# A change to a kernel

A Trainium2 kernel in raw Bass. Each change is traced through the code before it is run; then its result is given, and at the end why.

## The inputs

From the reference program:

~~~python
D_MODEL = 1024
BATCH = 1
SEQ = 256
DEPTH = 1
FOX_HEADS = 8
FOX_HEAD_DIM = 64
FOX_WIDTH = FOX_HEADS * FOX_HEAD_DIM
RET_HEADS = 4
RET_HEAD_DIM = 128
RET_WIDTH = RET_HEADS * RET_HEAD_DIM
MIX_WIDTH = FOX_WIDTH + RET_WIDTH
D_FF = 4 * D_MODEL
Q_BLOCK = 128
RET_CHUNK = 128
ROPE_BASE = 10000.0
EPS = 1e-6
N_MOD = 6
IN_COLS = 4 * FOX_WIDTH + FOX_HEADS + 4 * RET_WIDTH
DEPTH_2 = 2
NSA_HEADS = 8
NSA_KV_GROUPS = 2
NSA_HPG = NSA_HEADS // NSA_KV_GROUPS
NSA_HEAD_DIM = 64
NSA_WIDTH = NSA_HEADS * NSA_HEAD_DIM
NSA_KV_WIDTH = NSA_KV_GROUPS * NSA_HEAD_DIM
NSA_N_KV = 6
CMP_BLOCK = 32
CMP_STRIDE = 16
SEL_BLOCK = 64
SEL_TOP_N = 16
WINDOW = 512
NSA_QBLOCK = 64
POOL_WINDOWS = (2, 4, 8, 16)
POOL_GROUPS = len(POOL_WINDOWS)
POOL_WIDTH = D_MODEL - NSA_WIDTH
POOL_GROUP_DIM = POOL_WIDTH // POOL_GROUPS
A_IN = NSA_WIDTH + NSA_N_KV * NSA_KV_WIDTH + 3 * NSA_HEADS + POOL_WIDTH
GLA_HEADS = 4
GLA_KEY_WIDTH = D_MODEL // 2
GLA_VAL_WIDTH = D_MODEL
GLA_GATE_RANK = 16
def setup_inputs(seed=0):
    out = dict(first_inputs(seed))
    for name, value in second_inputs(seed + 1).items():
        if name != "x":
            out[name + "_2"] = value
    return out
def setup_inputs(seed=0):
    import zlib
    import numpy as np
    out = dict(_drawn_inputs(seed))
    spreads = {}
    factors = {'q_norm_gain': 8.0,
     'k_norm_gain': 8.0,
     'fox_out_gain': 8.0,
     'ret_out_gain': 7.239,
     'a_cmp_pos_2': 7.672,
     'a_cmp_b1_2': 54.69,
     'c_gate_b_2': 5.543}
    for name, (base, spread) in spreads.items():
        noise = np.random.default_rng([zlib.crc32(name.encode()), seed]).standard_normal(out[name].shape)
        drawn = base * np.exp(spread * noise) if base else spread * noise
        out[name] = __import__('jax').numpy.asarray(drawn.astype(out[name].dtype))
    for name, factor in factors.items():
        out[name] = (out[name] * factor).astype(out[name].dtype)
    return out
~~~

## The kernel

This version passes the check below. Parts that the changes do not touch are left out, as marked.

~~~python
from contextlib import ExitStack
import concourse.bass as bass
from concourse import mybir
F32 = mybir.dt.float32
F32R = mybir.dt.float32r
BF16 = mybir.dt.bfloat16
ACT = mybir.ActivationFunctionType
ALU = mybir.AluOpType
AX = mybir.AxisListType.X
P = 128
D = 1024
S = 256
NT = S // P
KC = D // P
FF = 4 * D
# ... lines 16 to 19 left out
TW = 1024
RAW = 6
SPL = 6
LEAD = 3
BLK = 4
KPT = 2
FFB = 256
MLP_STEPS = FF // FFB
MLP_TILES = 4 * MLP_STEPS
TURN = 6
# ... lines 30 to 36 left out
T_OUT = T_IN + BLK * len(W_IN)
T_MLP0 = T_OUT + 2 * BLK
# ... lines 39 to 71 left out
def raw_of(s):
    return W_AT[s]
# ... lines 74 to 130 left out
def block_program(nc, dram, out):
    with ExitStack() as ctx:
# ... lines 133 to 137 left out
        whi = sb("whi", [P, SPL, TW], F32R)
        wlo = sb("wlo", [P, SPL, TW], F32R)
        x = sb("x", [P, NT, D])
        hT = sb("hT", [P, KC, 2, S], F32R)
        hT_hi, hT_lo = hT[:, :, 0, :], hT[:, :, 1, :]
# ... lines 143 to 147 left out
        uhi = sb("uhi", [P, 2, 512], F32R)
        ulo = sb("ulo", [P, 2, 512], F32R)
        sc = sb("sc", [P, 2, 512])
        pr = sb("pr", [P, 2, 512])
        prT = sb("prT", [P, 2, 512])
# ... lines 153 to 185 left out
        AT = ctx.enter_context(nc.psum_tensor("AT", [P, 4, 512], F32))
        ident = cst[:, C_ID:C_ID + P]
        raw_full = [sem(f"raw_full{i}") for i in range(RAW)]
        hi_done = sem("hi_done")
        raw_done = sem("raw_done")
        w_used = sem("w_used")
# ... lines 192 to 221 left out
        up_out, uhi_done, ulo_done, usq, up_mm, up_tr = [sem(n) for n in (
            "up_out", "uhi_done", "ulo_done", "usq", "up_mm", "up_tr")]
        cross_out = sem("cross_out")
# ... lines 225 to 259 left out
        up_banks = lambda j: slice(0, 2) if j % 2 else slice(2, 4)
# ... lines 261 to 263 left out
        def rows_of(t):
            return slice(t * P, (t + 1) * P)
# ... lines 266 to 270 left out
        def split_dst(n, j):
            if n in (1, 7) and j == 0:
                return u4(uhi), u4(ulo)
            return hT_hi[:, 4 * j:4 * j + 4, :], hT_lo[:, 4 * j:4 * j + 4, :]
# ... lines 275 to 277 left out
        GLA_E = [(sc[:, 0, :], sc[:, 1, :], pr[:, 0, :]), (prT[:, 0, :], prT[:, 1, :], pr[:, 1, :])]
# ... lines 279 to 281 left out
        def _(sp):
            def slot_wait(r):
                if r >= RAW:
                    sp.wait_ge(raw_done, r - RAW + 1)
# ... lines 286 to 289 left out
            def fetch_w(s, src, view=None):
                fetch(raw_of(s), src, view)
                r = raw_of(s) + 1
# ... lines 293 to 295 left out
            def fetch_ada(r):
# ... lines 297 to 305 left out
                else:
                    rows = slice(n % KC * P, (n % KC + 1) * P)
                    col = ADA_ORDER[n // KC] * D
# ... lines 309 to 315 left out
            def fetch_out(w, s0, row0):
                q = 0
                for half in range(2):
                    for h in range(2):
                        for i in range(2):
                            fetch_w(s0 + q, *proj_tile(w, (row0 + 512 * half) % D + i * KPT * P, 512 * h))
                            q += 1
            w1_view = lambda d: d.rearrange("p (k n) -> p k n", k=4)
            def fetch_mlp(w1, w2, s0):
                at = lambda v, n: bass.ds(v, n) if not isinstance(v, int) else slice(v, v + n)
                def up(j, half):
                    src = w1[half * 512:(half + 1) * 512, at(j * FFB, FFB)]
                    return src.rearrange("(k p) n -> p k n", p=P), w1_view
                def down(j, f):
# ... lines 330 to 336 stand in the diff
                        for k, (src, view) in enumerate(steps(i * TURN + q)):
                            r = raw_of(s0 + 8 + 4 * q + k)
                            sp.wait_ge(raw_done, i * (4 * TURN) + (r - RAW + 1))
                            dst = raw_slot(r)
                            sp.dma_start(dst if view is None else view(dst), src).then_inc(raw_full[r % RAW], 16)
                for k, f in enumerate([up(15, 0), up(15, 1), down(13, 0), down(13, 1),
                                       down(14, 0), down(14, 1), down(15, 0), down(15, 1)]):
                    fetch_w(s0 + MLP_TILES - 8 + k, *f)
            for t in range(NT):
                sp.dma_start(x[:, t, :], dram["x"][0, rows_of(t), :]).then_inc(ld_x[t], 16)
            for r in range(4):
                fetch_ada(r)
            for q, (b, i) in enumerate(FIRST):
                fetch_w(T_IN + q, *proj_tile(dram["w_in"][0], i * KPT * P, W_IN[b]))
            for b, col in list(enumerate(W_IN))[FIRST_BLOCKS:]:
                fetch_block(dram["w_in"][0], T_IN + BLK * b, col)
            fetch_out(dram["w_out"][0], T_OUT, 0)
            fetch_mlp(dram["w_mlp_in"][0], dram["w_mlp_out"][0], T_MLP0)
            for b, (col, n) in enumerate(A_IN):
# ... lines 356 to 358 left out
            for b, col in enumerate(C_IN):
# ... lines 360 to 362 left out
            for t in range(NT):
                for j in range(2):
                    sp.wait_ge(src_ready, units(9) + 2 * t + j + 1)
                    sp.dma_start(out[0, rows_of(t), 512 * j:512 * (j + 1)],
# ... lines 367 to 369 left out
        def _(pool):
# ... lines 371 to 387 left out
            pool.wait_ge(h0_lo, KC)
# ... lines 389 to 456 left out
        def _(act):
# ... lines 458 to 463 left out
            def hi_to(s1):
                while nxt[0] <= s1:
                    s = nxt[0]
                    r = raw_of(s)
                    act.wait_ge(raw_full[r % RAW], raw_full_at(r))
                    if s >= SPL:
                        act.wait_ge(w_used, s - SPL + 1)
                    nc.scalar.activation(whi[:, s % SPL, :], raw_slot(r), ACT.Copy).then_inc(hi_done, 1)
                    nxt[0] += 1
            def tiles(s0, s1, after, first=()):
                for s in range(s0, s1):
                    if s - s0 not in first:
                        hi_to(s + LEAD)
                    for step in after.get(s - s0, ()):
                        step()
                    hi_to(s + LEAD)
            def quarter_hi(n, q):
                t, j = QUARTERS[n][q]
                act.wait_ge(tr_done, units(n) + q + 1)
                if n in T_LAST and in_hT(n, j):
                    act.wait_ge(w_used, T_LAST[n])
                nc.scalar.activation(split_dst(n, j)[0][:, :, rows_of(t)],
                                     tr_bank(n, t, j).rearrange("p (c s) -> p c s", c=4),
                                     ACT.Copy).then_inc(hThi_done, 1)
            def mod_row_out(n):
                for j in range(2):
                    act.wait_ge(mod_mm, 2 * n + 2)
                    i = ADA_ORDER[n]
                    nc.scalar.activation(acc[:, i * D + 512 * j:i * D + 512 * (j + 1)],
                                         AT[:, (0, 2, 0, 0, 0, 2)[n] + j, :], ACT.Copy).then_inc(mod_row, 1)
            def gate(z, e):
                return nc.scalar.activation(e, z, ACT.Sigmoid)
            def gate_table():
                gate(cst[:, C_ID:C_ID + 1], junk[:, :])
            def mlp(m, s0):
                j0 = m * MLP_STEPS
                def hi(k, i):
                    s, r = s0 + k, raw_of(s0 + k)
                    act.wait_ge(raw_full[r % RAW], i * (4 * TURN // RAW * 16) + raw_full_at(r))
                    act.wait_ge(w_used, i * (4 * TURN) + (s - SPL + 1))
                    nc.scalar.activation(whi[:, s % SPL, :], raw_slot(r), ACT.Copy).then_inc(hi_done, 1)
# ... lines 505 to 529 stand in the diff
                            hi(8 + 4 * q + k, i)
                        square_hi(2 + q, i)
                nxt[0] = s0 + MLP_TILES - 8
                hi_to(s0 + MLP_TILES - 7)
                square_hi(MLP_STEPS - 2)
                hi_to(s0 + MLP_TILES - 3)
                square_hi(MLP_STEPS - 1)
                hi_to(s0 + MLP_TILES - 1)
            act.dma_start(cvec[:, 0, :], dram["c"].rearrange("a (k p) -> p (a k)", p=P),
                          allow_slow_non_contiguous=True).then_inc(ld_c, 16)
            act.dma_start(cst[:, 0:C_MIX], dram["const_c"][:, 0:C_MIX]).then_inc(ld_cst, 16)
            act.wait_ge(acc_zero, 2)
            for w in range(2):
                act.dma_start(acc[0:1, 0:2 * D].rearrange("a (g w c) -> a g w c", g=BLK, w=2)[:, :, w, :],
# ... lines 544 to 550 left out
            for t in range(NT):
                act.wait_ge(rstd_ready, t + 1)
                nc.scalar.activation(proj[:, t, 0:D], x[:, t, :], ACT.Copy,
                                     scale=rstd[:, S_N1 + t:S_N1 + t + 1]).then_inc(xn_done, 1)
            for q in range(4):
                act.wait_ge(xt_tr, q + 1)
                nc.scalar.activation(xT[:, 4 * (q % 2):4 * (q % 2) + 4, rows_of(q // 2)],
                                     PJ[:, q, :].rearrange("p (c s) -> p c s", c=4), ACT.Copy).then_inc(xt_done, 1)
            act.wait_ge(xt_done, 4)
            def h_quarter(g):
                act.wait_ge(mod_mm, g + 1)
                c = 4 * g
                nc.scalar.activation(modc[:, c:c + 2], AT[:, 0, c:c + 2], ACT.Copy)
# ... lines 564 to 566 left out
                for k in (2 * g, 2 * g + 1):
                    c = 2 * g + k
                    how = dict(scale=modc[:, c + 2:c + 3], bias=modc[:, c:c + 1])
                    nc.scalar.activation(hT_hi[:, k, :], xT[:, k, :], ACT.Identity, **how).then_inc(h0_hi, 1)
                    if k >= 4:
                        act.wait_ge(h0_lo, k - 3)
                    nc.scalar.activation(pr[:, g % 2, S * (k % 2):S * (k % 2 + 1)], xT[:, k, :], ACT.Identity,
                                         **how).then_inc(h0_32, 1)
            hi_to(0)
            h_quarter(0)
            hi_to(2)
            nc.scalar.activation(identb[:, :], ident, ACT.Copy).then_inc(cast_done, 1)
            nc.scalar.activation(negb[:, :], cst[:, C_NEG:C_NEG + P], ACT.Copy).then_inc(cast_done, 1)
# ... lines 580 to 586 left out
            for g in range(1, BLK):
                hi_to(FIRST_BLOCKS * g + 1)
                h_quarter(g)
                hi_to(FIRST_BLOCKS * g + 2)
            act.wait_ge(ld_sm, 64)
            nc.scalar.activation(qkgain[:, 2:3], qkgain[:, 0:1], ACT.Copy, scale=0.125).then_inc(cast_done, 1)
            nc.scalar.activation(wsm2[:, :, 0:8], wsm[:, :, 0:8], ACT.Copy).then_inc(wsm_hi_done, 1)
            def ff_turned():
                act.wait_ge(ffT_mm, 1)
                nc.scalar.activation(lfT[:, :], AT[0:16, 0, 0:S], ACT.Copy).then_inc(ffT_done, 1)
# ... lines 597 to 600 left out
            def head_squares(b):
                act.wait_ge(w_used, T_IN + 10 + b)
# ... lines 603 to 606 left out
            def minus_cum():
                act.wait_ge(cum_mm, 1)
                act.wait_ge(acc_zero, 4)
                nc.scalar.activation(kT[64:72, :].rearrange("r (h s) -> r h s", h=8),
                                     AT[64:72, 1, 0:S].unsqueeze(1).broadcast_to([8, 8, S]), ACT.Copy,
                                     scale=-1.0).then_inc(cum_done, 1)
            def probs_out(n):
# ... lines 614 to 616 left out
                nc.scalar.activation(prT[:, n % 2, :], AT[:, 2, :], ACT.Copy).then_inc(at_trd, 1)
            def heads_out(f):
# ... lines 619 to 625 left out
                nc.scalar.activation(dst[:, 4 * j:4 * j + 4, rows_of(t)],
                                     AT[0:64, 2 + f % 2, :].rearrange("d (h s) -> d h s", h=4), ACT.Copy,
                                     scale=gain).then_inc(hd_done, 1)
            def block_out(pb, s_end, col, n=512, scale=1.0):
                act.wait_ge(w_used, s_end)
                for t in range(NT):
                    nc.scalar.activation(proj[:, t, col:col + n], bank(pb, t)[:, 0:n], ACT.Copy, scale=scale)\
# ... lines 633 to 648 left out
            def turned_out(f):
                t = f % 2
                act.wait_ge(rt_tr, f + 1)
                nc.scalar.activation(rows[:, f // 2, :].rearrange("d (h s) -> d h s", h=4)[:, :, rows_of(t)],
                                     AT[:, f % 2, :].rearrange("d (h s) -> d h s", h=4),
                                     ACT.Copy).then_inc(rt_done, 1)
# ... lines 655 to 661 left out
            def fox_gates():
                act.wait_ge(w_used, T_IN + 12)
                for t in range(NT):
                    gate(bank(2, t), proj[:, t, OG:OG + 512]).then_inc(bank_free[0], 1)
            def ret_gates():
                gate_table()
                act.wait_ge(w_used, T_IN + 32)
# ... lines 669 to 716 left out
            def keys_out():
                act.wait_ge(w_used, T_AIN + 4)
# ... lines 719 to 725 left out
            def nt_out(f, dst, n=64):
                act.wait_ge(nt_tr, f + 1)
                b = AT[0:n, 2 if f == 7 else 2 + f % 2, :]
                nc.scalar.activation(dst, b if len(dst.shape) == 2 else b.rearrange("d (h s) -> d h s", h=4),
                                     ACT.Copy).then_inc(nt_done, 1)
# ... lines 731 to 750 left out
            def cmp_out():
                act.wait_ge(ct_tr, 1)
                nc.scalar.activation(proj[0:HC, 0, PCT:PCT + S], AT[0:HC, 0, 0:S], ACT.Copy).then_inc(ct_done, 1)
            def u_out():
                act.wait_ge(w_used, T_AIN + 16)
                for t in range(NT):
                    nc.scalar.activation(proj[:, t, N_U:N_U + 512], bank(B_AIN + 3, t), ACT.Copy).then_inc(bank_free[1], 1)
            def means_out():
                for k in range(2):
                    act.wait_ge(pm_mm, k + 1)
                    nc.scalar.activation(proj[:, 1, RT_ + 512 * k:RT_ + 512 * (k + 1)], PJ[:, k, :],
                                         ACT.Copy).then_inc(pm_done, 1)
# ... lines 763 to 767 left out
            def nsa_hi(t):
                act.wait_ge(at_pv, PV_DONE[1][t])
                act.wait_ge(cv_mm, 1)
                act.wait_ge(w_used, T_AOUT)
                nc.scalar.activation(hT_hi[:, 0:4, rows_of(t)], AT[:, NSA_O[t], :].rearrange("p (c s) -> p c s", c=4),
                                     ACT.Copy).then_inc(on_hi, 1)
# ... lines 774 to 799 left out
            nc.scalar.activation(wsm2[:, :, 0:16], wsm[:, :, :], ACT.Copy).then_inc(wsm_hi_done, 1)
# ... lines 801 to 804 left out
            def rank_out():
                act.wait_ge(aT_mm, 1)
                nc.scalar.activation(aT, AT[0:32, 0, 0:S], ACT.Copy).then_inc(aT_done, 1)
            def gla_ln():
# ... lines 809 to 812 left out
                for t in range(NT):
                    nc.scalar.activation(prT[:, t, :], pr[:, t, :], ACT.Ln, bias=1.0).then_inc(z_ln, 1)
# ... lines 815 to 824 left out
            def g_out(f):
                act.wait_ge(g_tr, f + 1)
                nc.scalar.activation((qT, kT)[f % 2][:, 0:D].rearrange("d (h s) -> d h s", h=4)[:, :, rows_of(f // 2)],
                                     AT[:, (1, 2, 3, 1)[f], :].rearrange("d (h s) -> d h s", h=4),
                                     ACT.Copy).then_inc(g_trd, 1)
# ... lines 830 to 837 left out
            def r_gates(j):
                gate_table() if j == 0 else None
                act.wait_ge(w_used, T_CIN + 20 + 4 * j)
# ... lines 841 to 862 left out
        def _(dve):
# ... lines 864 to 872 left out
            def lo_to(s1):
                raw_to(W_AT[s1 + 1] if s1 + 1 < T_END else len(RAW_SEQ))
            def raw_to(end):
                while nxt[0] < end:
                    r = nxt[0]
                    kind, n = RAW_SEQ[r]
                    if kind == "w":
                        dve.wait_ge(hi_done, n + 1)
                        tt(wlo[:, n % SPL, :], raw_slot(r), whi[:, n % SPL, :].bitcast(F32),
                           ALU.subtract).then_inc(raw_done, 1)
                    else:
                        dve.wait_ge(raw_full[r % RAW], raw_full_at(r))
                        before, last_ada[0] = last_ada[0], r
                        if n < ADA_FIRST:
                            g, q = divmod(n, 4)
                            even, odd = acc[:, 512 * g:512 * (g + 1)], prT[:, g % 2, :]
# ... lines 889 to 893 left out
                            if q == 0 and g == 0:
                                dve.wait_ge(zeroed, 2)
                                stt(odd, raw_slot(r)[:, 512:], c, odd, ALU.mult, ALU.add).then_inc(raw_done, 1)
                            elif q == 0:
                                if g >= 2:
                                    dve.wait_ge(mod_mm, g - 1)
                                ts(odd, raw_slot(r)[:, 512:], c, None, ALU.mult).then_inc(raw_done, 1)
                            else:
                                dve.wait_ge(raw_done, before + 1)
                                stt(odd, raw_slot(r)[:, 512:], c, odd, ALU.mult, ALU.add).then_inc(raw_done, 1)
                        else:
                            dve.wait_ge(raw_done, before + 1)
                            sums = acc[:, ADA_ORDER[n // KC] * D:(ADA_ORDER[n // KC] + 1) * D]
                            stt(sums, raw_slot(r), cvec[:, 3, n % KC:n % KC + 1], sums, ALU.mult, ALU.add)\
                                .then_inc(raw_done, 1)
                    nxt[0] += 1
            def tiles(s0, s1, after, first=()):
                for s in range(s0, s1):
                    if s - s0 not in first:
                        raw_to(raw_of(s + LEAD) + 1)
                    for step in after.get(s - s0, ()):
                        step()
                    lo_to(s + LEAD)
            def quarter_lo(n, q):
# ... lines 918 to 920 left out
                tt(lo[:, :, rows_of(t)], tr_bank(n, t, j).rearrange("p (c s) -> p c s", c=4),
                   hi[:, :, rows_of(t)].bitcast(F32), ALU.subtract).then_inc(hTlo_done, 1)
# ... lines 923 to 930 left out
            half = lambda j: slice(512 * j, 512 * (j + 1))
            def product_wait(pb, t, h, s_end):
                if t == 0:
                    dve.wait_ge(prod_done, 2 * PROD[pb] + h + 1)
                elif pb in MLP_BANKS and h == 0:
                    dve.wait_ge(half_done, MLP_BANKS.index(pb) + 1)
                else:
                    dve.wait_ge(w_used, s_end[h])
            def add_gated(pb, t, h, s_end, gate):
                product_wait(pb, t, h, s_end)
                tmp = sc[:, h, :]
                xs = x[:, t, half(h)]
                ins = tt(tmp, bank(pb + h, t), gate[:, half(h)], ALU.mult)
# ... lines 944 to 946 left out
            def ln_half(n, pb, t, h, s_end):
                product_wait(pb, t, h, s_end)
                xs = x[:, t, half(h)]
# ... lines 950 to 952 left out
            def ln_end(n, t, between=None):
# ... lines 954 to 957 left out
                for j in range(2):
                    xs = x[:, t, half(j)]
                    link(stt(xs, xs, bn[:, t, 12:13], rows[:, 0, half(j)], ALU.subtract, ALU.mult))
                    rstd_wait() if j == 0 else None
                    stt(xs, xs, rstd[:, c:c + 1], rows[:, 1, half(j)], ALU.mult, ALU.add).then_inc(src_ready, 1)
                    between() if j == 0 and between else None
            def out_norm(n, pb, s_end, stage):
                lo_to(s_end[1] - 1)
                ln_half(n, pb, 0, 0, s_end)
                lo_to(s_end[1])
                ln_half(n, pb, 0, 1, s_end)
                lo_to(s_end[1] + 1)
                ln_end(n, 0)
                ln_half(n, pb, 1, 0, s_end)
                quarter_lo(stage, 0)
                ln_half(n, pb, 1, 1, s_end)
                ln_end(n, 1, lambda: quarter_lo(stage, 1))
                quarter_lo(stage, 2)
                quarter_lo(stage, 3)
            def mlp(m, s0):
                j0 = m * MLP_STEPS
                def lo(k, i):
                    s, r = s0 + k, raw_of(s0 + k)
                    dve.wait_ge(hi_done, i * (4 * TURN) + (s + 1))
                    tt(wlo[:, s % SPL, :], raw_slot(r), whi[:, s % SPL, :].bitcast(F32), ALU.subtract)\
                        .then_inc(raw_done, 1)
                def square(j, i=None, between=None):
                    n = j0 + j
                    at = lambda v, d: v if i is None else i * d + v
                    dve.wait_ge(cross_out, at(n + 1, TURN))
                    dve.wait_ge(ulo_done, at(n, TURN))
                    z = pr[:, 0, :].rearrange("p (f s) -> p f s", f=2)
                    tt(z, AT[:, up_banks(j), 0:S], z, ALU.add).then_inc(up_out, 1)
                    dve.wait_ge(up_out, at(n + 1, TURN))
                    stt(pr[:, 1, :], pr[:, 0, :], 0.0, pr[:, 0, :], ALU.max, ALU.mult).then_inc(usq, 1)
                    between() if between else None
                    dve.wait_ge(usq, at(n + 1, TURN))
# ... lines 995 to 1009 stand in the diff
                            lo(8 + 4 * q + k, i)
                        square(2 + q, i, lambda: lo(11 + 4 * q, i))
                nxt[0] = raw_of(s0 + MLP_TILES - 8)
                lo_to(s0 + MLP_TILES - 7)
                square(MLP_STEPS - 2, between=lambda: lo_to(s0 + MLP_TILES - 6))
                lo_to(s0 + MLP_TILES - 4)
                square(MLP_STEPS - 1, between=lambda: lo_to(s0 + MLP_TILES - 3))
                lo_to(s0 + MLP_TILES - 1)
            nc.vector.memset(rows[:, 0, 0:S], 0.0).then_inc(zeroed, 1)
            nc.vector.memset(prT[:, 0, :], 0.0).then_inc(zeroed, 1)
            dve.wait_ge(exp_c, 1)
            link(ts(cvec[:, 1, :], cvec[:, 1, :], 1.0, None, ALU.add))
            link(nc.vector.reciprocal(cvec[:, 2, :], cvec[:, 1, :]))
# ... lines 1023 to 1026 left out
            def h_low(g):
                for k in (2 * g, 2 * g + 1):
                    dve.wait_ge(h0_hi, k + 1)
                    dve.wait_ge(h0_32, k + 1)
                    tt(hT_lo[:, k, :], pr[:, g % 2, S * (k % 2):S * (k % 2 + 1)], hT_hi[:, k, :].bitcast(F32),
                       ALU.subtract).then_inc(h0_lo, 1)
# ... lines 1033 to 1039 left out
            tt(wsm2[:, :, 8:16], wsm[:, :, 0:8], wsm2[:, :, 0:8].bitcast(F32), ALU.subtract).then_inc(wsm_done, 1)
# ... lines 1041 to 1046 left out
            def ff_end():
                dve.wait_ge(ff_ln, 1)
                stt(lf[:, 4, :], lf[:, 0, :], 0.0, lf[:, 3, :], ALU.min, ALU.subtract).then_inc(ff_done, 1)
            def head_norm(b, col, sq0, between=None):
# ... lines 1051 to 1057 left out
                between() if between else None
                for t in range(NT):
# ... lines 1060 to 1064 left out
                    dve.nop().then_inc(bank_free[1 - b], 1)
# ... lines 1066 to 1077 left out
            def probs_out(n):
# ... lines 1079 to 1081 left out
                nc.vector.tensor_copy(prT[:, n % 2, :], AT[:, 2, :]).then_inc(at_trd, 1)
# ... lines 1083 to 1103 left out
            def rotate(b, dst, k):
                dve.wait_ge(w_used, T_IN + BLK * (b + 1))
                dve.wait_ge(ld_mix, 64)
                dve.wait_ge(hd_tr, 8)
                for t in range(NT):
# ... lines 1109 to 1119 left out
                    dve.nop().then_inc(rope_done, 1)
            def decayed(h):
                dve.wait_ge(rs_mm, h + 1)
                p_ = (pr, prT)[h // 2][:, h % 2, :]
# ... lines 1124 to 1161 left out
            s_end = (T_OUT + 6, T_OUT + 8)
            def norm2_half(t, h, between=None):
                add_gated(B_OUT, t, h, s_end, mod(2)).then_inc(x_upd, 1)
                between() if between else None
                dve.wait_ge(x_upd, 2 * t + h + 1)
                stt(qT[:, t * D + 512 * h:t * D + 512 * (h + 1)], mod(4)[:, half(h)], 1.0, x[:, t, half(h)],
                    ALU.add, ALU.mult)
            def norm2_end(t, between=None):
# ... lines 1170 to 1172 left out
                variance(c, 1, D)
                between() if between else None
                rstd_wait()
                dve.wait_ge(mod_row, 6)
                for j in range(2):
                    h = qT[:, t * D + 512 * j:t * D + 512 * (j + 1)]
                    stt(h, h, rstd[:, c:c + 1], mod(3)[:, half(j)], ALU.mult, ALU.add).then_inc(src_ready, 1)
            dve.wait_ge(mod_row, 4)
            lo_to(T_MLP0 - 1)
            norm2_half(0, 0)
            lo_to(T_MLP0)
            norm2_half(0, 1)
            norm2_end(0, lambda: lo_to(T_MLP0 + 1))
            norm2_half(1, 0, lambda: quarter_lo(2, 0))
            norm2_half(1, 1)
            norm2_end(1, lambda: quarter_lo(2, 1))
            quarter_lo(2, 2)
            quarter_lo(2, 3)
            mlp(0, T_MLP0)
            lo_to(T_AIN + 1)
            dve.wait_ge(mod_row, 8)
            for t in range(NT):
                for h in range(2):
                    add_gated(B_MLP0, t, h, (T_AIN, T_AIN), mod(5)).then_inc(src_ready, 1)
                for j in range(2):
                    quarter_lo(3, 2 * t + j)
                lo_to(T_AIN + 3)
            def block_keys():
                dve.wait_ge(ld_nsa, 48)
                dve.wait_ge(ld_nsm, 48)
                for i in range(2):
                    dve.wait_ge(nt_done, i + 1)
                    for a in range(2):
                        own = slice(64 * a, 64 * a + 64)
# ... lines 1207 to 1243 left out
            def cmp_max():
# ... lines 1245 to 1248 left out
                tt(csr, csr, wide(cred[:, 0, :], NCMP), ALU.subtract).then_inc(cs_sub, 1)
# ... lines 1250 to 1258 left out
            def weigh(n):
                br, t, heads = GROUPS[n]
                dve.wait_ge(at_exp, n + 1)
                h = slice(8 * br + heads[0], 8 * br + heads[-1] + 1)
# ... lines 1263 to 1266 left out
                p_ = pr[:, n % 2, :].rearrange("p (u k) -> p u k", u=len(heads))
                tt(p_, p_, wide(v, 512 // len(heads)), ALU.mult).then_inc(at_w, 1)
            def nsa_lo(t):
                dve.wait_ge(on_hi, t + 1)
                tt(hT_lo[:, 0:4, rows_of(t)], AT[:, NSA_O[t], :].rearrange("p (c s) -> p c s", c=4),
                   hT_hi[:, 0:4, rows_of(t)].bitcast(F32), ALU.subtract).then_inc(on_lo, 1)
            def pooled_lo():
                for g in range(4):
                    dve.wait_ge(pl_hi, 2 * (g // 2) + 2)
                    stt(u4(ulo)[:, g, :], PJ[:, 2 + g // 2, (g % 2) * S:(g % 2 + 1) * S], pscale[:, g:g + 1],
                        u4(uhi)[:, g, :].bitcast(F32), ALU.mult, ALU.subtract).then_inc(pl_lo, 1)
# ... lines 1278 to 1293 left out
            lo_to(T_AOUT + 7)
# ... lines 1295 to 1303 left out
            tt(wsm2[:, :, 16:32], wsm[:, :, :], wsm2[:, :, 0:16].bitcast(F32), ALU.subtract).then_inc(wsm_done, 1)
# ... lines 1305 to 1314 left out
            def gla_abs():
                for t in range(NT):
                    dve.wait_ge(z_mm, t + 1)
                    link(tt(la(t), AT[:, 2 + t, :], acc[:, GB:GB + 512], ALU.add))
                    stt(prT[:, t, :], la(t), -1.0, la(t), ALU.mult, ALU.max).then_inc(z_abs, 1)
            def gla_log():
                for t in range(NT):
                    dve.wait_ge(z_ln, t + 1)
                    stt(la(t), la(t), 0.0, prT[:, t, :], ALU.min, ALU.subtract).then_inc(loga_done, 1)
# ... lines 1324 to 1399 left out
        def _(pe):
            mm = nc.tensor.matmul
            def transposes(n, q, src, waits=()):
# ... lines 1403 to 1406 left out
                for c in range(4):
                    ins = nc.tensor.transpose(tr_bank(n, t, j)[:, c * P:(c + 1) * P], src(t, 4 * j + c), ident)
# ... lines 1409 to 1412 left out
            def busy(b, n):
                for _ in range(n):
                    mm(AT[:, b, 0:S], ident, cst[:, C_TRI:C_TRI + S], start=True, stop=True)
            def three(o, a, b, hi, lo, start, stop):
                mm(o, a, hi, start=start, stop=False)
                mm(o, a, lo, start=False, stop=False)
                return mm(o, b, hi, start=False, stop=stop)
            def tile_part(o, s, t, hi, lo, k0, n=512, start=False, stop=False):
                for kk in range(KPT):
                    w = slice(512 * kk, 512 * kk + n)
                    ins = three(o[:, 0:n], hi[:, k0 + kk, rows_of(t)], lo[:, k0 + kk, rows_of(t)], whi[:, s % SPL, w],
                                wlo[:, s % SPL, w], start and kk == 0, stop and kk == KPT - 1)
# ... lines 1425 to 1428 left out
            def tile_of(pb, s0, i, n=512):
                s = s0 + i
                pe.wait_ge(raw_done, raw_of(s) + 1)
                for t in range(NT):
                    if i == 0:
                        bank_wait(pb, t)
                    ins = tile_part(bank(pb, t), s, t, hT_hi, hT_lo, KPT * i, n, i == 0, i == BLK - 1)
                ins.then_inc(w_used, 1)
            def first_block(pb, s0, stage, turn1):
                for t in range(NT):
# ... lines 1439 to 1443 left out
                    for i in range(BLK):
                        if i % 2 == 0:
                            pe.wait_ge(hTlo_done, units(stage) + 2 * t + i // 2 + 1)
                        if t == 0:
                            pe.wait_ge(raw_done, raw_of(s0 + i) + 1)
                        ins = tile_part(bank(pb, t), s0 + i, t, hT_hi, hT_lo, KPT * i, 512, i == 0, i == BLK - 1)
                        if t == NT - 1:
                            ins.then_inc(w_used, 1)
            def out_first(pb, s0, q):
                h, i = q // 2, q % 2
                pe.wait_ge(raw_done, raw_of(s0 + q) + 1)
                for t in range(NT):
                    if i == 0:
                        bank_wait(pb + h, t)
                    ins = tile_part(bank(pb + h, t), s0 + q, t, u4(uhi), u4(ulo), KPT * i, start=i == 0)
                ins.then_inc(w_used, 1)
            def out_tile(pb, s0, k0, t, q):
                h, i = q // 2, q % 2
                s = s0 + 4 + q
                if t == 0:
                    pe.wait_ge(raw_done, raw_of(s) + 1)
                ins = tile_part(bank(pb + h, t), s, t, hT_hi, hT_lo, k0 + KPT * i, stop=i == 1)
                if t == NT - 1:
                    ins.then_inc(w_used, 1)
                elif i == 1:
# ... lines 1469 to 1476 left out
            def small(n, done):
                for k in range(KC):
                    mm(AT[0:2 * n, 0, 0:S], wsm2[:, k, 0:2 * n], hT_hi[:, k, :], start=k == 0, stop=False,
                       skip_group_check=True)
                    ins = mm(AT[0:n, 0, 0:S], wsm2[:, k, 0:n], hT_lo[:, k, :], start=False, stop=k == KC - 1,
                             skip_group_check=True)
                ins.then_inc(done, 1)
            def mod_bcast(n, bank0):
                pe.wait_ge(raw_done, ADA_AT[KC * n + KC - 1] + 1)
                i = ADA_ORDER[n]
                for j in range(2):
                    ins = mm(AT[:, bank0 + j, :], cst[:, C_TRI + P:C_TRI + 2 * P],
                             acc[:, i * D + 512 * j:i * D + 512 * (j + 1)], start=True, stop=True)
                    ins.then_inc(mod_mm, 1)
            def mlp(m, s0, pb, stage, src, early=None, spare=None):
# ... lines 1492 to 1520 stand in the diff
                        if middle and half:
                            middle()
                        for kk in range(4):
                            k = 4 * half + kk
                            for f in range(2):
                                o = AT[:, up_banks(j), :][:, f, :]
                                c = slice(kk * FFB + f * P, kk * FFB + (f + 1) * P)
                                mm(o, whi[:, s % SPL, c], hT[:, k, :, :].rearrange("p a s -> p (a s)"),
                                   start=k == 0, stop=False, skip_group_check=True)
                                ins = mm(o[:, 0:S], wlo[:, s % SPL, c], hT_hi[:, k, :], start=False, stop=k == KC - 1,
                                         skip_group_check=True)
                        ins.then_inc(w_used, 1)
                def down_part(j, s, f, t, h, first=False, last=False):
                    hi, low = u_slot(j)
                    w = slice(512 * h, 512 * (h + 1))
                    return three(bank(pb + h, t), hi[:, 2 * f + t, :], low[:, 2 * f + t, :], whi[:, s % SPL, w],
                                 wlo[:, s % SPL, w], first, last)
                def down(j, k0, i=None, first=False):
                    at = lambda v, d: v if i is None else i * d + v
                    pe.wait_ge(ulo_done, at(j0 + j + 1, TURN))
                    for f in range(2):
                        s = s0 + k0 + f
                        pe.wait_ge(raw_done, at(raw_of(s) + 1, 4 * TURN))
                        for t in range(NT):
                            for h in range(2):
                                if first and f == 0:
                                    bank_wait(pb + h, t)
                                ins = down_part(j, s, f, t, h, first and f == 0)
                        ins.then_inc(w_used, 1)
                busy(3, 1) if m else None
                transposes(stage, 1, src)
                busy(3, 2) if m else None
                up_first(0, 0)
                busy(3, 4) if m else None
                transposes(stage, 2, src)
                up_first(0, 1)
# ... lines 1557 to 1569 stand in the diff
                    pe.wait_ge(up_out, j0 + MLP_STEPS - 1)
                    spare()
                for t in range(NT):
                    if t == 0:
                        parts = [(j, f, h) for j in (14, 15) for h in range(2) for f in range(2)]
                    else:
                        parts = [(j, f, h) for h in range(2) for j in (14, 15) for f in range(2)]
                    for j, f, h in parts:
                        s = s0 + (60 if j == 14 else 62) + f
                        last = j == MLP_STEPS - 1 and f == 1
                        if t == 0 and h == 0:
                            if f == 0:
                                pe.wait_ge(ulo_done, j0 + j + 1)
                            pe.wait_ge(raw_done, raw_of(s) + 1)
                        elif t == NT - 1 and h == 1 and j == 14 and f == 1 and early:
# ... lines 1585 to 1588 left out
                        elif t == NT - 1 and h == 1:
                            ins.then_inc(w_used, 1)
                        elif t == NT - 1 and last:
                            ins.then_inc(half_done, 1)
            def softmax_scores(n):
# ... lines 1594 to 1600 left out
                mm(AT[:, S_BANK[n], :].rearrange("p (u k) -> p u k", u=n_heads)[:, :, kw - P:kw], identb[:, :],
                   negb[:, :].unsqueeze(1).broadcast_to([P, n_heads, P]), start=True, stop=False, skip_group_check=True)
                for u, h in enumerate(heads):
                    rows = slice(0, 104) if fox else slice(0, 64)
# ... lines 1605 to 1607 left out
                    ins = mm(o, q, kT[rows, k0:k0 + kw], start=False, stop=True, skip_group_check=True)
                ins.then_inc(at_mm, 1)
            def prob_transposes(n):
# ... lines 1611 to 1617 left out
                for c in range(4):
                    ins = nc.tensor.transpose(AT[:, 2, c * P:(c + 1) * P], pr[:, n % 2, c * P:(c + 1) * P], ident)
                ins.then_inc(at_tr, 1)
            def mixer(pb, s0, stage, turn1, cols, between):
                first_block(pb, s0, stage, turn1)
                for b, n in enumerate(cols):
                    for i in range(BLK):
                        if b:
                            tile_of(pb + b, s0 + BLK * b, i, n)
                        if b or i == BLK - 1:
                            for step in between.get(BLK * b + i, ()):
# ... lines 1629 to 1634 left out
            def mod_sums(g):
                for k in range(2):
                    if k == 0:
                        pe.wait_ge(ada_even, 4 * (g + 1))
                    else:
                        pe.wait_ge(raw_done, ADA_AT[4 * g + 3] + 1)
                    for i in range(4):
                        a = acc[:, 512 * g + P * i:512 * g + P * (i + 1)] if k == 0 else prT[:, g % 2, P * i:P * (i + 1)]
                        ins = mm(AT[:, 0, 4 * g + i:4 * g + i + 1], a, cst[:, C_TRI + P:C_TRI + P + 1],
                                 start=k == 0 and i == 0, stop=k == 1, skip_group_check=True)
# ... lines 1645 to 1648 left out
            def forget_turn():
                pe.wait_ge(ffT_done, 1)
                for t in range(NT):
                    ins = mm(AT[:, 0, 8 * t:8 * t + 8], lfT[:, rows_of(t)], cst[0:16, C_PK:C_PK + 8], start=True, stop=True)
# ... lines 1653 to 1660 left out
            def head_transposes(f):
# ... lines 1662 to 1669 left out
                for a in range(4):
                    h = 4 * j + a
                    ins = nc.tensor.transpose(AT[0:64, 2 + f % 2, a * P:(a + 1) * P],
                                              proj[:, t, c0 + 64 * h:c0 + 64 * (h + 1)], ident)
# ... lines 1674 to 1739 left out
            S_, T_, V_ = fox_scores, prob_transposes, fox_values
            between = {
# ... lines 1742 to 1771 left out
            for s, (b, i) in enumerate(FIRST):
                if b == FIRST_BLOCKS - 1 and i < BLK - 1:
                    mod_sums(i + 1)
                for t in range(NT):
                    if t == 0:
                        if b == 0:
                            pe.wait_ge(h0_lo, 2 * (i + 1))
                        pe.wait_ge(raw_done, raw_of(T_IN + s) + 1)
                    ins = tile_part(bank(b, t), T_IN + s, t, hT_hi, hT_lo, KPT * i, 512, i == 0, i == BLK - 1)
                ins.then_inc(w_used, 1)
# ... lines 1782 to 1851 left out
            def cmp_values():
                pe.wait_ge(ct_done, 1)
                for t in range(NT):
                    for c in range(4):
                        ins = mm(AT[:, NSA_O[t], c * P:(c + 1) * P], proj[0:HC, 0, VCB + c * P:VCB + (c + 1) * P],
                                 proj[0:HC, 0, PCT + t * P:PCT + (t + 1) * P], start=started(t, {0, 1}), stop=False,
                                 skip_group_check=True)
# ... lines 1859 to 1904 left out
            S_, T_, V_ = nsa_scores, nsa_probs, nsa_values
            between = {
# ... lines 1907 to 1918 left out
            between = {0: [lambda: V_(11), lambda: T_(12), lambda: S_(14)],
# ... lines 1920 to 2008 left out
            between = {
# ... lines 2010 to 2045 left out
~~~

## The check

Each version is built for the chip and then run in the instruction-level simulator with its race detector on. The run must end, and the outputs must be finite and agree with the reference within bounds. A version can fail by a data race, a semaphore race, a deadlock, NaN or inf, wrong values, a read of memory that it has not written, or a refusal by the build. The simulator fills memory that was never written with NaN and refuses most reads of bytes that still belong to an earlier tile.

## Change 1, to the kernel above

~~~diff
--- before.py
+++ after.py
@@ -330,7 +330,7 @@
                     return w2[at(j * FFB + f * P, P), :], None
                 def steps(m):
                     return [down(m + 1, 0), down(m + 1, 1), up(m + 3, 0), up(m + 3, 1)]
-                for k, f in enumerate([up(0, 0), up(0, 1), up(1, 0), up(1, 1), down(0, 0), down(0, 1), up(2, 0), up(2, 1)]):
+                for k, f in enumerate([up(0, 0), up(1, 0), up(0, 1), up(1, 1), up(2, 0), up(2, 1), down(0, 0), down(0, 1)]):
                     fetch_w(s0 + k, *f)
                 with sp.Fori(0, TURNS) as i:
                     for q in range(TURN):
@@ -505,25 +505,25 @@
                 def square_hi(j, i=None):
                     n = j0 + j
                     at = lambda v, d: v if i is None else i * d + v
-                    act.wait_ge(w_used, at(s0 + (4 if j < 2 else 4 * j if j < MLP_STEPS - 1 else MLP_TILES - 6), 4 * TURN))
+                    act.wait_ge(w_used, at(s0 + (4 * j if j < MLP_STEPS - 1 else MLP_TILES - 6), 4 * TURN))
                     act.wait_ge(usq, at(n, TURN))
                     nc.scalar.activation(pr[:, 0, :].rearrange("p (f s) -> p f s", f=2), AT[:, up_banks(j), S:],
                                          ACT.Copy).then_inc(cross_out, 1)
                     act.wait_ge(usq, at(n + 1, TURN))
                     nc.scalar.activation(u_slot(j)[0], blocks4(pr[:, 1, :]), ACT.Copy).then_inc(uhi_done, 1)
-                hi_to(s0 + 3)
+                hi_to(s0 + 5)
                 for t in range(NT):
                     if t == 0:
                         act.wait_ge(up_mm, m + 1)
                         if m:
                             act.wait_ge(usq, j0)
                     else:
-                        act.wait_ge(w_used, s0 + 2)
-                    nc.scalar.activation(pr[:, 0, t * FFB:(t + 1) * FFB], AT[:, 2 * t, 0:FFB], ACT.Relu)                        .then_inc(cross_out if t else up_out, 1)
-                act.wait_ge(up_tr, m + 1)
-                nc.scalar.activation(uhi[:, 0, :], AT[:, 3, :], ACT.Copy).then_inc(uhi_done, 1)
+                        act.wait_ge(w_used, s0 + 4)
+                    nc.scalar.activation((pr, prT)[t][:, 0, :], AT[:, t, :], ACT.Relu).then_inc(cross_out, 1)
+                for j in range(2):
+                    act.wait_ge(up_tr, 2 * m + j + 1)
+                    nc.scalar.activation(uhi[:, j, :], AT[:, j, :], ACT.Copy).then_inc(uhi_done, 1)
                 hi_to(s0 + 7)
-                square_hi(1)
                 with act.Fori(0, TURNS) as i:
                     for q in range(TURN):
                         for k in range(4):
@@ -995,15 +995,17 @@
                     dve.wait_ge(uhi_done, at(n + 1, TURN))
                     hi, low = u_slot(j)
                     tt(low, blocks4(pr[:, 1, :]), hi.bitcast(F32), ALU.subtract).then_inc(ulo_done, 1)
-                lo_to(s0 + 2)
-                dve.wait_ge(up_out, j0 + 1)
-                dve.wait_ge(cross_out, j0 + 1)
-                tt(pr[:, 1, :], pr[:, 0, :], pr[:, 0, :], ALU.mult).then_inc(usq, 1)
-                lo_to(s0 + 3)
-                dve.wait_ge(uhi_done, j0 + 1)
-                tt(ulo[:, 0, :], AT[:, 3, :], uhi[:, 0, :].bitcast(F32), ALU.subtract).then_inc(ulo_done, 1)
-                lo_to(s0 + 6)
-                square(1, between=lambda: lo_to(s0 + 7))
+                lo_to(s0 + 4)
+                for t in range(NT):
+                    dve.wait_ge(cross_out, j0 + t + 1)
+                    r = (pr, prT)[t]
+                    tt(r[:, 1, :], r[:, 0, :], r[:, 0, :], ALU.mult).then_inc(usq, 1)
+                    lo_to(s0 + 5)
+                for j in range(2):
+                    dve.wait_ge(uhi_done, j0 + j + 1)
+                    tt(ulo[:, j, :], AT[:, j, :], uhi[:, j, :].bitcast(F32), ALU.subtract).then_inc(ulo_done, 1)
+                    dve.nop().then_inc(up_out, 1)
+                lo_to(s0 + 7)
                 with dve.Fori(0, TURNS) as i:
                     for q in range(TURN):
                         for k in range(3):
@@ -1492,29 +1494,35 @@
                 j0 = m * MLP_STEPS
                 def up_first(t, half):
                     pe.wait_ge(hTlo_done, units(stage) + 2 * t + half + 1)
-                    s = s0 + half
-                    if t == 0:
-                        pe.wait_ge(raw_done, raw_of(s) + 1)
-                    for kk in range(4):
-                        k = 4 * half + kk
-                        w = slice(kk * FFB, (kk + 1) * FFB)
-                        ins = three(AT[:, 2 * t, 0:FFB], hT_hi[:, k, rows_of(t)], hT_lo[:, k, rows_of(t)],
-                                    whi[:, s % SPL, w], wlo[:, s % SPL, w], k == 0, k == KC - 1)
-                    if t == NT - 1:
-                        ins.then_inc(w_used, 1)
-                    elif half == 1:
-                        ins.then_inc(up_mm, 1)
+                    for j in range(2):
+                        s = s0 + 2 * half + j
+                        if t == 0:
+                            pe.wait_ge(raw_done, raw_of(s) + 1)
+                        for kk in range(4):
+                            k = 4 * half + kk
+                            w = slice(kk * FFB, (kk + 1) * FFB)
+                            o, a = AT[:, t, FFB * j:FFB * (j + 1)], (hT_hi[:, k, rows_of(t)], hT_lo[:, k, rows_of(t)])
+                            first = k == 0 and j == 0
+                            mm(o, a[0], whi[:, s % SPL, w], start=first, stop=False, skip_group_check=True)
+                            mm(o, a[0], wlo[:, s % SPL, w], start=False, stop=False, skip_group_check=True)
+                            ins = mm(o, a[1], whi[:, s % SPL, w], start=False, stop=k == KC - 1, skip_group_check=True)
+                        if t == NT - 1:
+                            ins.then_inc(w_used, 1)
+                        elif half == 1 and j == 1:
+                            ins.then_inc(up_mm, 1)
                 def turn_first():
-                    pe.wait_ge(usq, j0 + 1)
-                    for f in range(2):
-                        for t in range(NT):
-                            c = f * S + t * P
-                            ins = nc.tensor.transpose(AT[:, 3, c:c + P],
-                                                      pr[:, 1, t * FFB + f * P:t * FFB + (f + 1) * P], ident)
-                    ins.then_inc(up_tr, 1)
+                    pe.wait_ge(usq, j0 + 2)
+                    for j in range(2):
+                        for f in range(2):
+                            for t in range(NT):
+                                c = f * S + t * P
+                                ins = nc.tensor.transpose(AT[:, j, c:c + P],
+                                                          (pr, prT)[t][:, 1, j * FFB + f * P:j * FFB + (f + 1) * P], ident)
+                        ins.then_inc(up_tr, 1)
                 def up(j, k0, i=None, middle=None):
                     at = lambda v, d: v if i is None else i * d + v
-                    pe.wait_ge(up_out, at(j0 + max(j - 1, 1), TURN))
+                    if j > 2:
+                        pe.wait_ge(up_out, at(j0 + j - 1, TURN))
                     for half in range(2):
                         s = s0 + k0 + half
                         pe.wait_ge(raw_done, at(raw_of(s) + 1, 4 * TURN))
@@ -1557,13 +1565,12 @@
                 transposes(stage, 3, src)
                 up_first(1, 0)
                 up_first(1, 1)
-                up(1, 2, middle=turn_first)
-                down(0, 4, first=True)
+                up(2, 4, middle=turn_first)
+                down(0, 6, first=True)
                 with pe.Fori(0, TURNS) as i:
                     for q in range(TURN):
-                        up(2 + q, 6 + 4 * q, i)
                         down(1 + q, 8 + 4 * q, i)
-                up(14, 54)
+                        up(3 + q, 10 + 4 * q, i)
                 up(15, 56)
                 down(13, 58)
                 if spare:
~~~

### Trace

1. Hunks in order.
 - SP `fetch_mlp`: the first eight tiles become up(0,0), up(1,0), up(0,1), up(1,1), up(2,0), up(2,1), down(0,0), down(0,1).
 - ACT: `square_hi` waits `4 * j` for every j<15. The prologue has `hi_to(s0 + 5)`, two 512-wide Relus from AT banks 0 and 1 into `pr[:, 0]` and `prT[:, 0]`, and two `uhi` copies. `square_hi(1)` is gone.
 - DVE: two squares, two `ulo` subtractions, two nops on `up_out`. `square(1)` is gone.
 - PE `up_first`: two units per token tile in bank t. `turn_first` turns both units into banks 0 and 1. `up` waits on `up_out` only for j>2.
 - PE order: up(2,4), down(0,6), then a loop of down(1+q), up(3+q). `up(14, 54)` is removed.

2. Tile numbers. `s = s0 + 2 * half + j` gives half 0: s0 = up(0,0), s0+1 = up(1,0); half 1: s0+2 = up(0,1), s0+3 = up(1,1). up(2, 4) takes 4,5 and down(0, 6) takes 6,7. Loop trip m takes down(m+1) at 8+4m and up(m+3) at 10+4m, as `steps` fetches. With twelve trips, as the tail at 56 implies, m=0 gives 8,9 and 10,11; m=5 gives down(6) at 28 and up(8) at 30; m=11 gives down(12) at 52 and up(14) at 54. So up(14) moved into the loop, and up(15,56), down(13,58) follow. Every tile meets its consumer.

3. Is accumulation in a shared bank right? Bank t holds unit 0 in columns 0:256 and unit 1 in 256:512. Only k=0, j=0 has start=True. The Trainium skill's PSUM page says that the first flag clears the bits of the whole bank, and that a later matmul without it overwrites where bits are clear and adds where set. Unit 1 begins after the clear on disjoint columns, so it overwrites at k=0 and adds later. No second start occurs in that bank before the Relu.

4. Relu inputs. t=0 waits `up_mm` m+1, incremented at half 1, j=1, after both units. t=1 waits w_used s0+4: the t=1 calls increment for s0, s0+1, then s0+2, s0+3, so s0+4 is exactly the last. PE writes bank 1 while ACT reads bank 0, and banks 2,3 (up(2)) while ACT reads bank 1. No bank is shared.

5. Does `turn_first` overwrite banks 0,1 too soon? It waits usq j0+2. The second square waits cross_out j0+2, the second Relu's completion. Both reads are over. The sources `(pr, prT)[t][:, 1, j*FFB+f*P...]` were written by those squares, and destination column f*S+t*P is block 2f+t, which `down_part` reads.

6. up_tr: two increments per mlp; waits are 1,2 for m=0 and 3,4 for m=1. ACT reads bank 0 while PE may write bank 1. DVE subtracts from bank 0 after uhi_done j0+1, when ACT has left it; bank 1 likewise after j0+2.

7. Are the nops unsafe? `dve.nop().then_inc(up_out, 1)` follows a subtraction with no wait, and the Trainium skill's PSUM page warns that such an increment is no completion signal. The first consumer is up(3), waiting up_out j0+2 before writing banks 0,1. PE has already run `down(1)`, whose `pe.wait_ge(ulo_done, at(j0 + j + 1, TURN))` is j0+2, carried by the bank 1 subtraction itself. The later wait in `square(2)` is up_out j0+3, which needs its own add. Closed by the ulo_done wait.

8. up(2) has no up_out wait. It writes banks 2,3. No Relu or turn touches them now, and `busy(3, ...)` is PE's own. The old code wrote bank 2 earlier still, in `up_first(1,0)`. The mod_row readers up to 6 precede DVE's source rows and so hTlo_done. Nothing in the printed prologue is left unread there.

9. Counts. Prologue: cross_out, up_out, usq, uhi_done, ulo_done each +2. `square(2)` waits cross_out j0+3, ulo_done j0+2, up_out j0+3, usq j0+3, uhi_done j0+3: all next values but ulo_done's, which the prologue reaches. Middle up(8) waits up_out j0+7, given by square(6); last up(15) waits j0+14, from square(13). Each total is 16 per mlp, so m=1 and the `spare` wait at j0+15 stay right.

10. up(j) for j from 3 to 14 ends at s0+4j. For j=2, up ends at s0+6 but the wait is s0+8, after down(0). Is that merely late, or a cycle? down(0) needs ulo_done j0+1 and tiles 6,7, all prologue work. The late wait also protects u_slot(2) if it reuses slot 0, which down(0) reads. For j=3, up(3) follows down(1), freeing slot 1; j=14 follows down(12). j=15 keeps its old relation to down(13). The definition of `u_slot` is left out; slot 1 for unit 1 is what the two-slot shape indicates.

11. Deadlock trip by trip. ACT hi of s0+5 needs w_used s0, the previous product; s0+7 needs s0+2, from up_first(1,0). DVE `lo_to(s0 + 5)` stands after the first square, needing only the t=0 Relu. up(2) second half needs tile 5 and usq j0+2: both available. Loop q=0: hi(11) needs w_used s0+6, after up(2). lo(8), lo(9) feed down(1); lo(11) sits in square(2), which needs square_hi(2), which needs s0+8. None needs up(3). q=1: hi(15) needs s0+10, after down(1); square_hi(3) needs s0+12, after up(3), whose tile 11 comes from square(2). Last: hi of s0+57 needs s0+52, after up(13); square_hi(14) needs s0+56, after up(14), whose tile 55 comes from square(13). The chain advances.

12. Scratch reuse. DVE `square(2)` rewrites `pr[:, 1]` while transposes might read it? It waits ulo_done j0+2, hence uhi_done, hence up_tr, after all transposes. `square_hi(2)` rewrites `pr[:, 0]` after usq j0+2. `prT` is new here: Relu t=1 waits w_used s0+4, behind PE's hTlo_done waits, which order earlier DVE and PE users. Any Pool user is left out.

13. Bank 1 is written earlier than before, by `up_first(1,0)` after hTlo_done 3. `tr_bank` and the last mod_bcast are left out. Old code already wrote banks 0 and 2 with quarters pending, and `busy(3, ...)` bank 3; only a quarter or row kept in bank 1 could collide, and no printed line shows one still unread.

14. Weighing: no printed fault. The riskiest access is up(3)'s write to bank 1 behind a nop increment, closed by down(1)'s ulo_done wait. The residual risk is an unseen user of AT bank 1 or `prT`. The forecast is a pass.

Verdict before the run: it passes the check (chance of passing: 83 in 100).

### Result

The version deadlocked.

~~~text
DeadlockException: Deadlock detected!
simulate(): machine quiescent with 43 timeline(s) still parked — deadlock:
  core 0 I-1250: parked on SemWait { wait: SyncWait { sync_type: semaphore, id: 141, ant_name: Some("src_ready"), wait_mode: sem_ge_imm, wait_value: Some(12), wait_reg: None }, receive_overhead_ns: 8 }
  core 0 I-1641: parked on SemWait { wait: SyncWait { sync_type: semaphore, id: 142, ant_name: Some("tr_done"), wait_mode: sem_ge_imm, wait_value: Some(8), wait_reg: None }, receive_overhead_ns: 8 }
  core 0 I-241: parked on SemWait { wait: SyncWait { sync_type: semaphore, id: 107, ant_name: Some("raw_done"), wait_mode: sem_ge_imm, wait_value: Some(83), wait_reg: None }, receive_overhead_ns: 0 }
  core 0 I-3284: parked on SemWait { wait: SyncWait { sync_type: semaphore, id: 143, ant_name: Some("hThi_done"), wait_mode: sem_ge_imm, wait_value: Some(8), wait_reg: None }, receive_overhead_ns: 7 }
  core 0 I-5588: parked on SemWait { wait: SyncWait { sync_type: semaphore, id: 107, ant_name: Some("raw_done"), wait_mode: sem_ge_imm, wait_value: Some(83), wait_reg: None }, receive_overhead_ns: 29 }
[cut]
~~~

## Trying a fix

The message, cut after five entries, shows one wait on `raw_done` 83 at I-241 and one at I-5588, `tr_done` 8 at I-1641, `hThi_done` 8 at I-3284 and `src_ready` 12 at I-1250. Likely I-5588 is PE in `up_first(0, 1)`, whose `s = s0 + 2 * half + j` now needs tile s0+2. DVE has stopped at `lo_to(T_MLP0 + 1)` and waits in `quarter_lo(2, 3)` for ACT, which waits for quarter 3's transposes. PE issues those only after `up_first(0, 1)`: a cycle. The old line needed s0+1, already split. A repair can free quarter 3 from tiles s0+2 and s0+3. `out_norm` stops at `s_end[1] + 1` too; reordering PE inside `mlp` serves every `mlp` call and rests on no unprinted ACT fetch order.

~~~diff
--- before.py
+++ after.py
@@ -1562,6 +1562,7 @@
                 busy(3, 4) if m else None
                 transposes(stage, 2, src)
+                pe.wait_ge(hTlo_done, units(stage) + 2)
+                transposes(stage, 3, src)
                 up_first(0, 1)
-                transposes(stage, 3, src)
                 up_first(1, 0)
                 up_first(1, 1)
~~~

Quarter 3 is transposed without the new tiles, so ACT and DVE finish the quarters and reach `hi_to(s0 + 5)` and `lo_to(s0 + 4)`, which need from PE only tiles before s0 released. The explicit `hTlo_done` wait keeps the ordering that `up_first(0, 1)` gave quarter 3. No count changes. The risks are the unprinted `tr_bank`, a user of bank 1 or `prT`, or a fault further on that the deadlock hid; these leave a pass likely. Chance of passing: 80 in 100.

The patched version passed the check.

The run confirms that moving quarter 3's transposes ahead of `up_first(0, 1)` ends the hang, for every `mlp` call, though not on a chip. The reorder cures the fault and keeps the paired units. In return, `up_first(0, 1)` now stands behind quarter 3's transposes and whatever they wait for. The added `hTlo_done` wait was not tested alone; whether it is needed rests on the left-out `tr_bank` and the waits in `transposes`.

## Why change 1 failed

The rule comes from the code: each queue stops at an unmet wait, so a wait must not depend on work queued behind it. Before the change, `up_first(0, 1)` needed only tile s0+1, which the callers' `lo_to(T_MLP0 + 1)` and `lo_to(s_end[1] + 1)` cover. A chip would likely hang too (not run), since the semaphore waits themselves form the cycle.

The trace in hindsight. Step 11 went wrong. It began with "ACT hi of s0+5 needs w_used s0" and DVE's `lo_to(s0 + 5)`, so it assumed that DVE had already entered `mlp`. It never asked who splits s0+2 and s0+3 for `up_first(0, 1)`.

Step 2 had the new numbers, with s0+2 and s0+3 in half 1. Setting the printed PE order against the end of DVE's norm code, before `mlp(0, T_MLP0)`, was enough.

Step 9 compared totals inside `mlp` only, and "The chain advances" held only from a state that was never reached. Step 14's "no printed fault" was therefore false; it placed the residual risk on an unseen user of bank 1 or `prT`, not on these printed waits. The checks of banks, of the nop increments and of the loop tiles do not bear on this hang.

To carry over. When a change makes an early matmul group consume more weight tiles, find how far the splitting engine has gone before that point, including in the caller, and check that its next split does not stand behind a wait that only later work on the PE queue can meet.
